# Two-layer three-branch trunk with sparse attention, convolution and Strassen-computed gates

A Trainium2 kernel in Tile, and a series of changes to it. Each change is traced through the code, then its result is given.

For each of two layers the kernel multiplies the normalised input, split into a high and a low F32R part, with column chunks of the weights; load_unit fetches a block, high and low split it, and three TensorE products per block gather in a PSUM accumulator. Generators kept in turns and stages (transposes, attention, convolution norm, mixtures) are advanced between blocks by background. Gate values are Tanh results stored in the DRAM tiles gates[b], some by early_steps and some by the strassen generators listed in FAST, save the last pair of FAST, whose results stay on chip in kept_res. The generator combine runs the remaining projections and the three output products, while RATES decides how many strassen steps are traced after each of its yields, and fetch finishes a strassen whose gates are needed. Tile derives all waits from the traced accesses and gives a slot to a new tile only after the accesses of the old one.

## The inputs

The reference program's inputs, by name, type and shape:

~~~text
x: float32 [1, 256, 2048]
norm_w: float32 [2, 2048]
w_in: float32 [2, 2048, 18064]
conv_w: float32 [2, 31, 1, 1024]
conv_b: float32 [2, 1024]
conv_ln_w: float32 [2, 1024]
conv_ln_b: float32 [2, 1024]
w_a_out: float32 [2, 1024, 2048]
w_b_out: float32 [2, 1024, 2048]
w_c_out: float32 [2, 1024, 2048]
w_out: float32 [2, 2048, 2048]
final_norm_w: float32 [2048]
~~~

## The kernel

This version passes the check below. Parts that the changes do not touch are left out, as marked.

~~~python
from contextlib import ExitStack, nullcontext
from functools import partial
import concourse.bass as bass
import concourse.tile as tile
from concourse import mybir
from concourse._compat import with_exitstack
F32 = mybir.dt.float32
F32R = mybir.dt.float32r
U16 = mybir.dt.uint16
AF = mybir.ActivationFunctionType
ALU = mybir.AluOpType
AX = mybir.AxisListType
P = 128
S = 256
NT = S // P
D = 2048
KD = D // P
CW = 1024
KC = CW // P
DEPTH = 2
NH = 8
NIH = 16
TOPK = 64
TAPS = 31
PRE = 2
URGENT = 10 ** 6
EPS = 1e-6
NEG = -1e30
TAKEN = -3e38
RATES = (1.85, 1.85, 1.8, 1.9)
TURN = (8, 8)
EARLY = (4, 6)
LATE = (6, 6)
MERGED = ((3, 7), (3, 6), (3, 5))
FAST = ((2, 0), (0, 0), (0, 1))
SCALE = float(128 ** -0.5)
WI_SCALE = float(16 ** -0.5 * 128 ** -0.5)
O_QA, O_KA, O_VA, O_ZA = 0, 1024, 1280, 1536
O_QI, O_KI, O_WI = 2560, 4608, 4736
O_UA, O_UG, O_ZB = 4752, 5776, 6800
O_QC, O_KC, O_VC, O_ZC, O_G = 7824, 8848, 9872, 10896, 11920
P_CW, P_CB, P_LW, P_LB, P_END = 0, 248, 256, 264, 272
C_NW, C_X, C_ID, C_ONE, C_CB, C_SM, C_UP, C_COS, C_SIN, C_PR = (
    0, 32, 544, 672, 800, 1056, 1184, 1312, 1568, 1824)
C_END = C_PR + DEPTH * P_END
@with_exitstack
def trunk(ctx: ExitStack, tc: tile.TileContext, x, xt, w_in, w_a, w_b, w_c, w_out,
          fnw, consts, out):
    nc = tc.nc
    cp = ctx.enter_context(tc.tile_pool(name="consts", bufs=1))
    wp = ctx.enter_context(tc.tile_pool(name="weights", bufs=1))
    sp = ctx.enter_context(tc.tile_pool(name="slots", bufs=1))
    tp = ctx.enter_context(tc.tile_pool(name="temps", bufs=1))
    dp = ctx.enter_context(tc.tile_pool(name="scratch", bufs=1, space=bass.MemoryType.DRAM))
    ap = ctx.enter_context(tc.tile_pool(name="acc", bufs=2, space=bass.MemoryType.PSUM))
    mp = ctx.enter_context(tc.tile_pool(name="mm", bufs=2, space=bass.MemoryType.PSUM))
    cst = cp.tile([P, C_END], F32, name="cst")
    xin = x.rearrange("(t p) d -> p t d", p=P)
    first = [None]
    def queued():
        return tc.issue_after(first[0].ins) if first[0] is not None else nullcontext()
    idle = tp.tile([P, P], F32, tag="dg", bufs=1, name="idle")
    nc.vector.memset(idle, 0.0)
    eps = cp.tile([P, 1], F32, name="eps")
    nc.vector.memset(eps, EPS)
    ident = cst[:, C_ID:C_ID + P]
    upper = cst[:, C_UP:C_UP + P]
    ones = cst[:, C_ONE:C_ONE + P]
    upper_r, ones_r = (cp.tile([P, P], F32R, name=n) for n in ("upper_r", "ones_r"))
    def heads(a, n):
        return a.unsqueeze(1).to_broadcast([a.shape[0], n, a.shape[-1]])
# ... lines 72 to 76 left out
    uid = [0]
    def nm(s):
        uid[0] += 1
        return f"{s}_{uid[0]}"
    def slot(dt=F32):
        return sp.tile([P, KC, S], dt, tag="s8", bufs=12, name=nm("s8"))
    def big():
        return [slot(), slot()]
    def at(b, k):
        return b[k // KC][:, k % KC, :]
    def parts(n, own=()):
        own = list(own)
        return own + [slot(F32R).rearrange("p (k w) t -> p k w t", w=2) for _ in range(n // 4 - len(own))]
    def part(b, i, k, n=1, ts=slice(0, S)):
        return b[k // 4][:, k % 4:k % 4 + n, i, ts]
    def hi(b, k, n=1, ts=slice(0, S)):
        return part(b, 0, k, n, ts)
    def lo(b, k, n=1, ts=slice(0, S)):
        return part(b, 1, k, n, ts)
    def split_at(b, k, n, src, ts=slice(0, S)):
        split(hi(b, k, n, ts), lo(b, k, n, ts), src)
    def mm_tile():
        return mp.tile([P, 1024], F32, tag="mm", name=nm("mm"))
    def acc_tile():
        return ap.tile([P, 2, 512], F32, tag="acc", name=nm("acc"))
    def t4(dt=F32):
        return tp.tile([P, 1024], dt, tag="t4", bufs=8, name=nm("t4"))
    def ev():
        return tp.tile([P, 512], F32, tag="ev", bufs=3, name=nm("ev"))
    def small(w=16, bufs=8):
        return tp.tile([P, w], F32, tag=f"sm{w}", bufs=bufs, name=nm("sm"))
    waiting = []
    count = [0]
    stages = []
    def advance(e):
        try:
            e[1] = count[0] + next(e[0])
        except StopIteration:
            (stages if e in stages else turns).remove(e)
    turns = []
    def background(mm):
        for es in (turns, [e for e in stages if e[2]()][:wide[0]]):
            due = sorted((e for e in es if e[1] <= count[0]), key=lambda e: (e[3], e[1]))
            for e in due[:pace[0]]:
                with tc.issue_after(mm.ins), tc.issue_after(lows[0].ins), tc.issue_after(highs[0].ins):
                    advance(e)
    def settle():
        while turns:
            advance(turns[0])
    def words(slots):
        if slots:
            both = sp.tile([P, 4096], U16, tag="s8", bufs=12, name=nm("s8"))
            return both[:, :2048], both[:, 2048:]
        return tuple(tp.tile([P, 2048], U16, tag="t4", bufs=8, name=nm("t4")) for _ in range(2))
    def turn_in(src, dst, then=None, slots=True, turn=TURN, early=False):
        own, cols = words(slots)
        rows = own.rearrange("p (t w d) -> p t w d", t=NT, w=2)
        s16 = src.bitcast(U16).rearrange("p t (d w) -> p t d w", w=2)
        with tc.high_priority():
            for i in range(2):
                nc.scalar.copy(rows[:, :, i, :], s16[:, :, :, i])
        def steps():
            yield turn[0]
            with tc.high_priority() if turn in MERGED else nullcontext():
                for t in range(NT):
                    nc.sync.dma_start(cols.rearrange("p (g t) -> p g t", g=8)[:, :, t * P:(t + 1) * P],
                                      own[:, t * 1024:(t + 1) * 1024], transpose=True)
            yield turn[1]
            halves_ = cols.rearrange("p (w f t) -> p w f t", w=2, f=4)
            into = own.bitcast(F32).rearrange("p (f t) -> p f t", f=4) if dst is None else dst
            d16 = into.bitcast(U16).rearrange("p f (t w) -> p f t w", w=2)
            bound = turn == LATE or turn in MERGED
            with tc.issue_after(lows[0].ins) if bound else nullcontext(), tc.high_priority() if bound else nullcontext():
                nc.vector.tensor_copy(d16[:, :, :, 1], halves_[:, 1])
            with tc.issue_after(highs[0].ins) if bound else nullcontext(), tc.high_priority() if bound else nullcontext():
                (nc.vector.tensor_copy if early else nc.scalar.copy)(d16[:, :, :, 0], halves_[:, 0])
            more = None
            if dst is None:
                more = then(into, cols.bitcast(F32).rearrange("p (f t) -> p f t", f=4))
            elif then is not None:
                more = then()
            if hasattr(more, "send"):
                yield from more
        entry = [steps(), count[0], lambda: True, 0]
        turns.append(entry)
        advance(entry)
        return entry
    def start(gen, ready=lambda: True, rank=0):
        stages.append([gen, 0, ready, rank])
        return stages[-1]
    def finish():
        while stages:
            advance(stages[0])
    every = [1]
    pace = [1]
    wide = [2]
    sums = []
    def add_taps():
        while sums:
            sums.pop(0)()
    def drain(after):
        with tc.issue_after(after.ins):
            add_taps()
        if waiting and waiting[0][0] <= 0 and count[0] % every[0] == 0:
            with tc.issue_after(highs[0].ins):
                for f in waiting.pop(0)[1]:
                    f()
        for it in waiting:
            it[0] -= 1
    def flush():
        while waiting:
            for f in waiting.pop(0)[1]:
                f()
            add_taps()
        add_taps()
    newest = [None]
    landed = [None]
    lows = [None]
    highs = [None]
    def paced(dst, src):
        mark, copy = small(3, 12), small(5, 4)
        with tc.high_priority():
            nc.scalar.copy(mark, landed[0][:, 0, 0:3])
        seen = nc.gpsimd.tensor_copy(copy[:, :3], mark)
        with tc.issue_after(seen.ins):
            nc.gpsimd.dma_start(dst, src)
    def operands(shape):
        return tuple(wp.tile(shape, F32R, tag=t, bufs=3, name=nm(t)) for t in ("wh", "wl"))
    def load_unit(w, k0, kn, segs, dst=None):
        n = sum(c for _, c in segs)
        raw = wp.tile([P, kn, n], F32, tag="raw", bufs=6, name=nm("raw"))
        if dst is None:
            dst = operands([P, kn, n])
        count[0] += 1
        with tc.high_priority():
            o = 0
            for c0, c in segs:
                src = w[k0 * P:(k0 + kn) * P, c0:c0 + c].rearrange("(k p) c -> p k c", p=P)
                rows = slice(0, P)
                if count[0] == 2:
                    nc.scalar.dma_start(raw[:64, :, o:o + c], src[:64])
                    rows = slice(64, P)
                with queued():
                    dma = nc.sync.dma_start(raw[rows, :, o:o + c], src[rows])
                if count[0] <= 9:
                    first[0] = dma
                o += c
            if count[0] == 9:
                with queued():
                    first[0] = nc.sync.dma_start(cst[:, C_ID:], consts[:, C_ID:])
        return (raw, *dst)
    def high(u):
        with tc.high_priority():
            highs[0] = nc.scalar.copy(u[1], u[0])
        landed[0] = u[1].bitcast(F32)
    def low(u):
        with tc.high_priority():
            sub = nc.vector.tensor_sub(u[2], u[0], u[1].bitcast(F32))
        lows[0] = sub
        drain(sub)
    def unit(*args, **kw):
        u = load_unit(*args, **kw)
        high(u)
        low(u)
        return u[1:]
    def mult(o, lhsT, rhs, start, stop):
        newest[0] = nc.tensor.matmul(o, lhsT, rhs, start=start, stop=stop, skip_group_check=True)
        return newest[0]
    def chunk_T(w, c0, n, act, nk, t0=0):
        acc = acc_tile()
        nf = n // P
        nt = S - t0
        ku = min(8, 1024 // n)
        for k0 in range(0, nk, ku):
# ... lines 251 to 256 left out
            for k in range(ku):
                for f in range(nf):
                    mm = mult(acc[:, f, :nt], wl[:, k, f * P:(f + 1) * P], hi(act, k0 + k)[:, 0, t0:],
                              False, k0 + k == nk - 1)
            background(mm)
        return acc[:, :nf, :2 * nt]
    def total(acc, dst):
        with tc.high_priority():
            nt = acc.shape[2] // 2
            nc.scalar.copy(dst, acc[:, :, nt:])
            nc.vector.tensor_add(dst, acc[:, :, :nt], dst)
    def summed(acc):
        nf = acc.shape[1]
        v = ev()[:, :nf * acc.shape[2] // 2]
        v3 = v.rearrange("p (f t) -> p f t", f=nf)
        total(acc, v3)
        return v, v3
    def chunk_first(act, units):
        acc = acc_tile()
        for k0 in range(0, KD, 2):
            ks, between = units(k0)
# ... lines 278 to 280 left out
            for m, (n, (k, w_)) in enumerate(order):
                if m == len(ks) and between:
                    between()
                i, j = ((0, 0), (1, 0), (0, 1))[n]
                for t in range(NT):
                    mm = mult(acc[:, t, :], part(act, i, k)[:, 0, t * P:(t + 1) * P], w_[j],
                              k == 0 and n == 0, k == KD - 1 and n == 2)
            background(mm)
        return acc
    def token_products(accs, n, w_, act, k0, ku, nk, ts):
        for i, j in ((0, 0), (1, 0), (0, 1)):
            for t, acc in zip(ts, accs):
                for k in range(ku):
                    a = part(act, i, k0 + k, 1, slice(t * P, (t + 1) * P))[:, 0, :]
                    mm = mult(acc[:, :n], a, w_[j][:, k, :], k0 + k == 0 and i == 0 and j == 0,
                              k0 + k == nk - 1 and j == 1)
        return mm
    def chunk_steps(w, segs, act, nk, ku=2, whole=False):
        acc = acc_tile()
        n = sum(c for _, c in segs)
        accs = [acc[:, t, :] for t in range(NT)]
        for k0 in range(0, nk, ku):
            background(token_products(accs, n, unit(w, k0, ku, segs), act, k0, ku, nk, range(NT)))
            yield
        return acc if whole else accs
    def chunk_W(w, c0, act):
        acc = acc_tile()
        for k0 in range(0, KD, 2):
            background(token_products([acc[:, t, :] for t in range(NT)], 512, unit(w, k0, 2, [(c0, 512)]), act, k0, 2, KD,
                                      range(NT)))
        return acc
    def chunk_N(*args, **kw):
        steps = chunk_steps(*args, **kw)
        while True:
            try:
                next(steps)
            except StopIteration as e:
                return e.value
    def rsqrt_mean(ssum, n, buf=None):
        w_ = ssum.shape[-1]
        if buf is None:
            buf = small(8)[:, :4 * w_]
        if not isinstance(buf, tuple):
            buf = tuple(buf[:, i * w_:(i + 1) * w_] for i in range(4))
        r, m, a, b = buf
        with tc.high_priority(offset=URGENT):
            nc.scalar.activation(r, ssum, AF.Sqrt, scale=1.0 / n, bias=eps)
            nc.vector.tensor_scalar(m, ssum, 1.0 / n, EPS, op0=ALU.mult, op1=ALU.add)
            nc.vector.reciprocal(r, r)
            nc.vector.tensor_mul(a, r, r)
            nc.vector.scalar_tensor_tensor(b, m, -0.5, a, op0=ALU.mult, op1=ALU.mult)
            nc.vector.scalar_tensor_tensor(r, b, 1.5, r, op0=ALU.add, op1=ALU.mult)
        return r
    def warm_sqrt():
        d = small(1, 2)
        tc.keep_in_program_order(nc.scalar.activation(d, eps, AF.Sqrt))
    def diag_cols(r):
        dg = tp.tile([P, S], F32, tag="dg", bufs=1, name=nm("dg"))
        with tc.high_priority(offset=URGENT):
            for t in range(NT):
                nc.vector.tensor_scalar(dg[:, t * P:(t + 1) * P], ident, r[:, t:t + 1], None, op0=ALU.mult)
        return dg
    def split(h, l, src):
        nc.scalar.copy(h, src)
        nc.vector.tensor_sub(l, src, h.bitcast(F32))
    def pair(n):
        return tuple(tp.tile([P, n], F32R, tag=t, bufs=2, name=nm(t)) for t in ("ph", "pl"))
    def rope(acc, dst, halves=None):
        a, a3 = summed(acc)
        nh, nt = a3.shape[1:]
        dst = a3 if dst is None else dst
# ... lines 352 to 361 left out
    def complete(e):
        while e in stages or e in turns:
            advance(e)
    def gate_steps(c0, o, b, w, hx, done, park=None, slots=(True, True), turn=TURN, need=(), ks=(0, 4)):
        def gated(k, z, v):
            for e in need:
                complete(e)
            nc.scalar.activation(v, z, AF.Silu)
            yield 1
            nc.vector.scalar_tensor_tensor(z, v, 0.5, o[:, k:k + 4, :], op0=ALU.mult, op1=ALU.mult)
            yield 1
            if park is None:
                b.extend(parts(4))
                h_, l_ = hi(b, k, 4), lo(b, k, 4)
            else:
                h_, l_ = v.bitcast(F32R), z.bitcast(F32R)
            nc.scalar.copy(h_, z)
            yield 1
            nc.vector.tensor_sub(l_, z, h_.bitcast(F32))
            if park is not None:
                for i, v_ in enumerate((h_, l_)):
                    nc.gpsimd.dma_start(park[:, k:k + 4, i], v_)
        for k in ks:
            a = yield from chunk_steps(w, [(c0 + k * P, 512)], hx, KD, whole=True)
            done.append(turn_in(a, None, partial(gated, k), slots[k // 4], turn))
    def gate(*args, **kw):
        done = []
        for _ in gate_steps(*args, done, **kw):
            pass
        return done
# ... lines 392 to 406 left out
    def x_squares(xc, ssq, q, ts, offset=URGENT):
        n = xc[0].shape[-1]
        sq = ev()
        with tc.high_priority(offset=offset):
            for xt, t in zip(xc, ts):
                nc.scalar.activation(sq[:, :n], xt, AF.Square, accum_out=ssq[:, t, q:q + 1])
    def x_turn(xc, ps=None, k0=0, k1=4):
        if ps is None:
            ps = mm_tile().rearrange("p (k t) -> p k t", t=S)
        for kk in range(k0, k1):
            for i in range(NT):
                nc.tensor.transpose(ps[:, kk, i * P:(i + 1) * P], xc[:, i, kk * P:(kk + 1) * P], ident)
        return ps
    def x_parts(ps, xn, k, nw, n):
        xT, ux = xn
        xs = xT[k // KC][:, k % KC:k % KC + n, :]
        nc.vector.tensor_mul(xs, ps, nw[:, k:k + n].unsqueeze(2).to_broadcast([P, n, S]))
        split_at(ux, k, n, xs)
    def ssq_total(ssq):
        s = small(2)[:, :ssq.shape[1]]
        with tc.high_priority(offset=URGENT):
            nc.vector.reduce_sum(s, ssq, axis=AX.X)
        return s
    x1 = dp.tile([NT, P, D], F32, name="x1")
    parked = [dp.tile([P, KC, 2, S], F32R, name=f"parked{b}") for b in range(3)]
    gates = [dp.tile([NT, P, D], F32, name=f"gates{b}") for b in range(3)]
    xn = (big(), parts(KD))
    def load_x(k):
        with tc.high_priority(offset=URGENT), queued():
            dma = nc.sync.dma_start(xn[0][k // KC][:, k % KC:k % KC + 2, :], xt[:, k:k + 2, :])
        first[0] = dma
# ... lines 438 to 443 left out
    for layer in range(DEPTH):
# ... lines 445 to 449 left out
        rb = tp.tile([P, S], F32, tag="rb", bufs=1, name=nm("rb"))
        seg = [[(O_UG, 512)], [(O_UA, 512)]]
        with tc.manual_schedule(engines={nc.vector.engine}), ExitStack() as order:
            def x_pair(k, xT=xT, layer=layer):
                if layer == 0 and k == 0:
                    return cst[:, C_X:C_ID].rearrange("p (k t) -> p k t", k=2)
                return xT[k // KC][:, k % KC:k % KC + 2, :]
            def scale_x(i):
                k = i * 2
                xs = x_pair(k)
                if layer:
                    nc.vector.tensor_mul(xs, xs, heads(rb, 2))
                else:
                    for j in range(2):
                        nc.vector.scalar_tensor_tensor(xs[:, j, :], xs[:, j, :], nw[:, k + j:k + j + 1], rb,
                                                       op0=ALU.mult, op1=ALU.mult)
                nc.scalar.copy(hi(hx, k, 2), xs)
            def low_x(i):
                k = i * 2
                xs = x_pair(k)
                nc.vector.tensor_sub(lo(hx, k, 2), xs, hi(hx, k, 2).bitcast(F32))
            def spread(v):
                rps = mm_tile()
                with tc.high_priority(offset=URGENT), tc.issue_after(newest[0].ins):
                    nc.tensor.matmul(rps[:, :S], ones, v, start=True, stop=True)
                nc.scalar.copy(rb, rps[:, :S])
            def roots(v):
                rps = mm_tile()
                with tc.high_priority(offset=URGENT), tc.issue_after(newest[0].ins):
                    for t in range(NT):
                        nc.tensor.matmul(rps[:, t:t + 1], v[:, t * P:(t + 1) * P], ones[:, :1], start=True, stop=True)
                state["r"] = rsqrt_mean(rps[:, :NT], D)
                state["dg"] = diag_cols(state["r"])
# ... lines 483 to 500 left out
            def load(n=1):
                for _ in range(n):
                    if todo:
                        loaded.append(load_unit(w, *todo.pop(0)))
            def convert(n=1):
                for _ in range(n):
                    if loaded:
                        u = loaded.pop(0)
                        high(u)
                        low(u)
                        ready.append(u)
            def advance_units(k0):
                load()
                convert()
                return next_unit(k0), None
            def next_unit(k0):
                _, wh, wl = ready.pop(0)
                return [(k0 + k, (wh[:, k, :], wl[:, k, :])) for k in range(wh.shape[1])]
            state = {}
            def x_high(k):
                for j in range(k, k + 2):
                    nc.scalar.activation(hi(ux, j)[:, 0, :], x_pair(k)[:, j - k, :], AF.Copy, scale=nw[:, j:j + 1])
            def x_low(k):
                for j in range(k, k + 2):
                    nc.vector.scalar_tensor_tensor(lo(ux, j)[:, 0, :], x_pair(k)[:, j - k, :], nw[:, j:j + 1],
                                                   hi(ux, j)[:, 0, :].bitcast(F32), op0=ALU.mult, op1=ALU.subtract)
# ... lines 527 to 540 left out
            def step(k):
                x_high(k)
                high(loaded[0])
                x_low(k)
                for n in range(2 if k == 2 else 1):
                    if n:
                        high(loaded[0])
                    low(loaded[0])
                    ready.append(loaded.pop(0))
                for q in {4: (0,), 6: (2, 4), 8: (6,), 10: (8,), 12: (10, 12), 14: (14,)}.get(k, ()):
                    x_square(q)
# ... lines 552 to 569 left out
                    def between():
                        step(2)
                        load_x(6)
                        load()
# ... lines 574 to 586 left out
            def start_1(k0):
                if k0 == 2:
                    x_parts(x_turn(tail), xn, 12, nw, 4)
                if k0 == 14:
                    state["r"] = rsqrt_mean(ssq_total(ssq), D)
                    state["dg"] = diag_cols(state["r"])
                return advance_units(k0)
# ... lines 594 to 612 left out
        for j in range(2):
# ... lines 614 to 628 left out
            def begin(j=j, yT=yT, cv=cv, pr=pr):
                for q in reversed(range(TAPS)):
                    waiting.append([4, [partial(taps, yT, cv, pr, j * 4, q)]])
                    if q % 8 == 0:
                        waiting.append([4, []])
            turn_in(u, yT[:, j * 4:j * 4 + 4, :], begin, turn=(TURN, EARLY)[j == 0], early=True)
        qcT = slot()
# ... lines 636 to 647 left out
        def diag(b):
            return (b[:, :512].rearrange("p (h t) -> p h t", h=2)[:, :, 0:P],
                    b[:, 512:768].rearrange("p (h t) -> p h t", h=2))
# ... lines 651 to 708 left out
        ki = tp.tile([P, 2 * S], F32R, tag="ki", bufs=1, name=nm("ki")).rearrange("p (i c t) -> p i c t", i=2, c=1)
# ... lines 710 to 769 left out
        def chosen(sc, bs, cb):
            for n in range(TOPK // 8):
                m8 = small(8)[-sc.shape[0]:]
                nc.vector.max(m8, sc)
                nc.vector.match_replace(sc, m8, sc, TAKEN)
                if n % 2:
                    yield 1
            nc.vector.tensor_scalar(bs, sc, -2e38, NEG, op0=ALU.is_gt, op1=ALU.mult)
            nc.vector.tensor_tensor(bs, bs, cb, op=ALU.min)
        def early(b, j):
            for _ in early_steps(b, j):
                pass
        three = ((0, 0), (0, 1), (1, 0))
        def index_near(qa2=qa2, ki=ki, wp_=wp_, bias=bias):
            cb = cst[:, C_CB + P:C_CB + S]
            sc = tp.tile([P, S], F32, tag="sc", bufs=2, name=nm("sc"))
            bs = tp.tile([P, S], F32, tag="bias", bufs=2, name=nm("bias"))
# ... lines 787 to 811 left out
        def index_far(qb2=qb2, ki=ki, wi=wi, bias=bias):
            cb = cst[:, C_CB:C_CB + S]
            sc = tp.tile([P, S], F32, tag="sc", bufs=2, name=nm("sc"))
            bs = tp.tile([P, S], F32, tag="bias", bufs=2, name=nm("bias"))
# ... lines 816 to 834 left out
        start(index_near())
        def early_steps(b, j):
            a = yield from chunk_steps(w, [(O_G + b * D + j * 512, 512)], hx, KD)
            sg_ = t4().rearrange("p (t d) -> p t d", t=NT)
            with tc.high_priority():
                for t in range(NT):
                    nc.scalar.activation(sg_[:, t, :], a[t], AF.Tanh, scale=0.5)
            nc.gpsimd.dma_start(gates[b][:, :, j * 512:(j + 1) * 512].rearrange("t p d -> p t d"), sg_)
        def attend(t, c, qaT=qaT, kaT=kaT, va=va, bias=bias):
# ... lines 844 to 885 left out
            for s in range(t + 1):
                for i, (u, v) in enumerate(((va[0], ph), (va[0], pl), (va[1], ph))):
                    nc.tensor.matmul(po[:, :512], u[:, s, c * P:(c + 1) * P], v[:, s * 512:(s + 1) * 512],
                                     start=s == 0 and i == 0, stop=s == t and i == 2)
            nc.scalar.copy(qaT[:, c * 4:c * 4 + 4, ts_], po[:, :512].rearrange("p (h t) -> p h t", h=4))
        sparse = []
        for t in range(NT):
            for c in range(2):
                sparse.append(start(attend(t, c), lambda t=t, bias=bias: t in bias))
        def conv_norm(cv=cv, pr=pr):
            work = t4()
            ph_ = pair(512)[0]
            def fold(w_, first, second):
                w4 = w_.rearrange("p (c t) -> p c t", c=4)
                nc.vector.tensor_add(w4, first, second)
                nc.vector.tensor_add(w_[:, :512], w_[:, :512], w_[:, 512:])
                nc.vector.tensor_add(w_[:, :S], w_[:, :S], w_[:, S:2 * S])
                h, l = ph_[:, :S], ph_[:, S:2 * S]
                nc.scalar.activation(h, w_[:, :S], AF.Copy, scale=1.0 / CW)
                nc.vector.scalar_tensor_tensor(l, w_[:, :S], 1.0 / CW, h.bitcast(F32), op0=ALU.mult, op1=ALU.subtract)
            def means():
                ps = mm_tile()
                for i in range(2):
                    nc.tensor.matmul(ps[:, :S], ones_r, ph_[:, i * S:(i + 1) * S], start=i == 0, stop=i == 1)
                return ps
            fold(work, cv[:, :4, :], cv[:, 4:, :])
            yield 5
            ps = means()
            sq = [t4().rearrange("p (c t) -> p c t", c=4) for _ in range(2)]
            for i in range(2):
                cs = cv[:, i * 4:i * 4 + 4, :]
                nc.vector.tensor_sub(cs, cs, heads(ps[:, :S], 4))
                nc.scalar.activation(sq[i], cs, AF.Square)
                yield 1
            fold(work, *sq)
            yield 5
            vs = means()
            r = rsqrt_mean(vs[:, :S], 1, t4())
            for i in range(2):
                cs = cv[:, i * 4:i * 4 + 4, :]
                yield 1
                nc.vector.tensor_mul(cs, cs, heads(r, 4))
                yield 1
                for c in range(4):
                    cc = i * 4 + c
                    lw, lb = pr[:, P_LW + cc:P_LW + cc + 1], pr[:, P_LB + cc:P_LB + cc + 1]
                    nc.scalar.activation(cs[:, c, :], cs[:, c, :], AF.Silu, bias=lb, scale=lw)
        normed = start(conv_norm(), lambda: not waiting and not sums, 1)
        for j in range(4):
            pace[0] = 1 + j // 2
            early(1, j)
        mix = [slot(F32R).rearrange("p a b -> p (a b)").rearrange("p (k i t) -> p k i t", k=KC, i=2)
               for _ in range(4)]
        def mixtures():
            for h in range(2):
                f = []
                for u in range(2):
                    v = t4().rearrange("p (k t) -> p k t", k=4)
                    nc.vector.tensor_add(v, hx[2 * u + h][:, :, 0, :].bitcast(F32), hx[2 * u + h][:, :, 1, :].bitcast(F32))
                    f.append(v)
                (a11, a21), (a12, a22) = ((v[:, :, :P], v[:, :, P:]) for v in f)
                m1, m2 = (t4().rearrange("p (n k t) -> p n k t", n=2, k=4) for _ in range(2))
                yield 1
                for n, (o, x_, y_, op) in enumerate((
                        (m1[:, 0], a21, a22, ALU.subtract), (m1[:, 1], m1[:, 0], a11, ALU.subtract),
                        (m2[:, 0], a12, m1[:, 1], ALU.add), (m2[:, 1], a11, a21, ALU.subtract))):
                    nc.vector.tensor_tensor(o, x_, y_, op=op)
                    split(mix[n][:, 4 * h:4 * h + 4, 0, :], mix[n][:, 4 * h:4 * h + 4, 1, :], o)
                    yield 1
        start(mixtures(), rank=1)
        gated = {2: gate(O_ZC, qcT, [], w, hx, park=parked[2], slots=(True, False))}
        gated[0] = []
        za = gate_steps(O_ZA, qaT, [], w, hx, gated[0], park=parked[0], slots=(False, False), turn=LATE, need=sparse)
        for _ in range(KC):
            next(za)
        gb = []
        fast = FAST
        gated[1] = []
        zb = gate_steps(O_ZB, cv, gb, w, hx, gated[1], slots=(False, False), turn=LATE, need=[normed])
        flush()
        finish()
        pace[0], wide[0] = 1, 2
        mg = [v.rearrange("p a b -> p (a b)").rearrange("p (j t d) -> p j t d", j=2, t=NT) for v in big()]
        def turn(j, mg=mg):
            yield 3
            ps = mm_tile().rearrange("p (k t) -> p k t", t=S)
            for kk in range(4):
                for t in range(NT):
                    nc.tensor.transpose(ps[:, kk, t * P:(t + 1) * P], mg[j // 2][:, j % 2, t, kk * P:(kk + 1) * P],
                                        ident)
            mx[j], = parts(4)
            with tc.high_priority():
                split_at(mx, j * 4, 4, ps)
        mx = [None] * 4
        def turned(j, z, v):
            split_at(mx, j * 4, 4, z)
        back = []
        def unpark(b):
            for e in gated[b]:
                complete(e)
            g = parts(KC)
            back[:0] = [partial(paced, g[k // 4][:, k % 4], parked[b][:, k]) for k in range(KC)]
            return g
        kind = [0]
        def combine():
            kind[0] = 2
            yield from za
            yield from zb
            yield from early_steps(2, 2)
            for e in gated[1]:
                complete(e)
            gx = gb
            for n, b in enumerate((1, 2, 0)):
                if n == 1:
                    kind[0] = 3
                    gx = unpark(2)
                    yield from early_steps(2, 3)
                if n == 2:
                    gx = ahead
                kind[0] = min(n, 1)
                for j in range(4):
                    if n == 1 and j == 3:
                        ahead = unpark(0)
                    need = (b, j // 2) if (b, j // 2) in fast else None
                    if need != fast[-1]:
                        sg_ = t4().rearrange("p (t d) -> p t d", t=NT)
                        fetch(need, partial(paced, sg_, gates[b][:, :, j * 512:(j + 1) * 512].rearrange("t p d -> p t d")))
                    y = yield from chunk_steps((w_a, w_b, w_c)[b][layer], [(j * 512, 512)], gx, KC, whole=True)
                    if need == fast[-1]:
                        sg_ = fetch(need, lambda: kept_res[j % 2])
                    with tc.high_priority():
                        dst = mg[j // 2][:, j % 2]
                        if n == 0:
                            nc.vector.scalar_tensor_tensor(dst, sg_, 1.0, y, op0=ALU.add, op1=ALU.mult)
                        else:
                            nc.vector.scalar_tensor_tensor(sg_, sg_, 1.0, y, op0=ALU.add, op1=ALU.mult)
                            if n == 1:
                                nc.gpsimd.dma_start(dst, sg_, accum_op=ALU.add)
                            else:
                                nc.vector.tensor_add(dst, dst, sg_)
                    if n == 2 and j < 3:
                        mx[j], = parts(4)
                        turn_in(mg[j // 2][:, j % 2], None, partial(turned, j), False, MERGED[j])
                    elif n == 2:
                        start(turn(j))
        kept_res = []
        def fetch(need, f):
            while need is not None and any(g == need for g, _ in fast_):
                advance_fast()
            if need is not None and need != fast[-1]:
                while back:
                    back.pop(0)()
            return f()
        def mixed(n):
            return lambda i, k: mix[n][:, k, i, :]
        def plain(t, k0):
            return lambda i, k: part(hx, i, k0 + k, 1, slice(t * P, (t + 1) * P))[:, 0, :]
        def product(o, act, u, w_, onto=False):
            for n, (i, j) in enumerate(((0, 0), (1, 0), (0, 1))):
                for k in range(2):
                    mult(o, act(i, 2 * u + k), w_[j][:, k, :], u == 0 and n == 0 and k == 0 and not onto,
                         u == 3 and n == 2 and k == 1)
        def summands(a_, b_, op=ALU.add, dst=None):
            o = t4().rearrange("p (k c) -> p k c", k=2) if dst is None else dst
            with tc.high_priority(), tc.issue_after(lows[0].ins):
                nc.vector.tensor_tensor(o, a_, b_, op=op)
            return o
        def halves(src):
            u = (src, *operands([P, 2, 512]))
            high(u)
            low(u)
            return u[1:]
        def strassen(b, jj):
            c0 = O_G + b * D + jj * 1024
            kept = []
            pa, pb = mm_tile(), mm_tile()
            o1, o5, o6, o7 = pa[:, :512], pa[:, 512:], pb[:, :512], pb[:, 512:]
            def block(k0, c, u):
                return load_unit(w, k0 + 2 * u, 2, [(c0 + c, 512)], dst=(None, None))[0]
            def firsts(u):
                pair_ = block(0, 0, u), block(0, 512, u)
                return *pair_, summands(*pair_)
            b11, b12, s5 = firsts(0)
            yield 1
            for u in range(4):
                product(o1, plain(0, 0), u, halves(b11))
                yield 1
                product(o5, mixed(0), u, halves(s5))
                b22 = block(KC, 512, u)
                s6 = tp.tile([P, 1024], F32, tag=("ph", "pl")[u % 2], bufs=2, name=nm("s6")).rearrange(
                    "p (k c) -> p k c", k=2)
                summands(s5, b22, dst=s6)
                kept.append(s6)
                yield 2
                product(o6, mixed(1), u, halves(s6))
                s7 = summands(b12, b22)
                yield 2
                product(o7, mixed(3), u, halves(s7))
                if u < 3:
                    b11, b12, s5 = firsts(u + 1)
                yield 2
            res = [t4().rearrange("p (t d) -> p t d", t=NT) for _ in range(2)]
            c11, c21, c12, c22 = (r[:, t, :] for r in res for t in range(NT))
            with tc.high_priority():
                nc.scalar.copy(c11, o1)
                nc.vector.tensor_add(c21, o6, c11)
                nc.vector.tensor_add(c22, o7, c21)
                nc.vector.tensor_sub(c22, o5, c22)
                nc.scalar.activation(c22, c22, AF.Tanh, scale=0.5)
            yield 3
            for u in range(4):
                b21 = block(KC, 0, u)
                product(o1, plain(0, KC), u, halves(b21), True)
                s4 = summands(kept[u], b21, dst=kept[u])
                yield 1
                product(o7, plain(1, KC), u, halves(s4), True)
                yield 2
                product(o5, mixed(2), u, halves(block(KC, 512, u)), True)
                yield 1
            with tc.high_priority():
                nc.scalar.activation(c11, o1, AF.Tanh, scale=0.5)
                nc.vector.tensor_sub(c12, o5, c21)
                nc.vector.tensor_add(c21, o7, c21)
                nc.scalar.activation(c12, c12, AF.Tanh, scale=0.5)
                nc.scalar.activation(c21, c21, AF.Tanh, scale=0.5)
            if (b, jj) == fast[-1]:
                kept_res.extend(res)
                return
            for q in range(2):
                j = jj * 2 + q
                back.extend(partial(paced, gates[b][t, :, j * 512:(j + 1) * 512], res[q][:, t, :])
                            for t in range(NT))
            yield 3
        fast_ = [((b, jj), strassen(b, jj)) for b, jj in fast]
        def advance_fast():
            try:
                return next(fast_[0][1])
            except StopIteration:
                fast_.pop(0)
                return 0
        owed = 0
        for _ in combine():
            owed += RATES[kind[0]]
            for _ in range(2):
                if back:
                    back.pop(0)()
            while owed >= 0 and fast_:
                owed -= advance_fast()
        last = layer == DEPTH - 1
        warm_sqrt()
        if last:
            ssq = small(10).rearrange("p (t j) -> p t j", t=NT)
            xf = [slot(), slot()]
            xfr = [v.rearrange("p a b -> p (a b)") for v in xf]
            fw = slot()
            fwr = fw.rearrange("p a b -> p (a b)")
            nc.sync.dma_start(fwr, fnw.partition_broadcast(P))
        else:
            ssq = small(8).rearrange("p (t j) -> p t j", t=NT)
            xn = (big(), parts(KD))
        nwn = cst[:, C_NW + (DEPTH - 1) * KD:C_NW + DEPTH * KD]
        def residual(c0, n):
            xc = t4()[:, :NT * n].rearrange("p (t d) -> p t d", t=NT)
            if layer == 0:
                nc.sync.dma_start(xc, xin[:, :, c0:c0 + n])
            else:
                nc.sync.dma_start(xc, x1[:, :, c0:c0 + n].rearrange("t p d -> p t d"))
            return xc
        def emit_x(xc, accs, q, c0, ts):
# ... lines 1155 to 1158 left out
            if last:
                sq = ev()
                for t in ts:
                    with tc.high_priority(offset=URGENT):
                        nc.scalar.activation(sq[:, :n], xc[:, t, :], AF.Square, accum_out=ssq[:, t, q:q + 1])
                    nc.vector.tensor_mul(xfr[t][:, c0:c0 + n], xc[:, t, :], fwr[:, c0:c0 + n])
            else:
                x_squares([xc[:, t, :] for t in ts], ssq, q, ts)
                if q < 3:
                    turn_in(xc, None, lambda z, v: x_parts(z, xn, c0 // P, nwn, 4), False, MERGED[2])
        def store_x(xc, c0):
            if not last:
                n = xc.shape[-1]
                nc.scalar.dma_start(x1[:, :, c0:c0 + n].rearrange("t p d -> p t d"), xc)
        for q in range(3 if last else 4):
            c0 = q * 512
            tail = residual(c0, 512)
# ... lines 1176 to 1222 left out
def kernel(x, norm_w, w_in, conv_w, conv_b, conv_ln_w, conv_ln_b, w_a_out, w_b_out, w_c_out, w_out,
# ... lines 1224 to 1227 left out
    def col(a, k):
        return np.asarray(a).reshape(DEPTH, k, P).transpose(2, 0, 1)
# ... lines 1230 to 1239 left out
    for name, a in ins.items():
        a = np.ascontiguousarray(a)
        arrays[f"in_{name}_dram"] = a
        args.append(nc.dram_tensor(f"in_{name}_dram", a.shape, mybir.dt.from_np(a.dtype), kind="ExternalInput").ap())
    args.append(nc.dram_tensor("out_0_dram", (S, D), F32, kind="ExternalOutput").ap())
# ... lines 1245 to 1249 left out
~~~

## The check

Each version is built for the chip and then run in the instruction-level simulator with its race detector on. The run must end, and the outputs must be finite and agree with the reference within bounds. A version can fail by a data race (a PSUM bank conflict among them), a semaphore race, a deadlock, NaN or inf, wrong values, a read of memory that it has not written, or a refusal by the build. The simulator fills memory that was never written with NaN and refuses most reads of bytes that still belong to an earlier tile. Tile gives a tile its slot at its first write; tiles of one tag take their slots in the order in which the code first writes them, while other ready work may be reordered; a deadlock over slots is found when the kernel is built.

## Change 1, to the kernel above

~~~diff
--- before.py
+++ after.py
@@ -27,12 +27,12 @@
 EPS = 1e-6
 NEG = -1e30
 TAKEN = -3e38
-RATES = (1.85, 1.85, 1.8, 1.9)
+RATES = (2.35, 2.35, 2.35, 2.35)
 TURN = (8, 8)
 EARLY = (4, 6)
 LATE = (6, 6)
 MERGED = ((3, 7), (3, 6), (3, 5))
-FAST = ((2, 0), (0, 0), (0, 1))
+FAST = ((2, 0), (2, 1), (0, 0), (0, 1))
 SCALE = float(128 ** -0.5)
 WI_SCALE = float(16 ** -0.5 * 128 ** -0.5)
 O_QA, O_KA, O_VA, O_ZA = 0, 1024, 1280, 1536
@@ -52,7 +52,7 @@
     sp = ctx.enter_context(tc.tile_pool(name="slots", bufs=1))
     tp = ctx.enter_context(tc.tile_pool(name="temps", bufs=1))
     dp = ctx.enter_context(tc.tile_pool(name="scratch", bufs=1, space=bass.MemoryType.DRAM))
-    ap = ctx.enter_context(tc.tile_pool(name="acc", bufs=2, space=bass.MemoryType.PSUM))
+    ap = ctx.enter_context(tc.tile_pool(name="acc", bufs=1, space=bass.MemoryType.PSUM))
     mp = ctx.enter_context(tc.tile_pool(name="mm", bufs=2, space=bass.MemoryType.PSUM))
     cst = cp.tile([P, C_END], F32, name="cst")
     xin = x.rearrange("(t p) d -> p t d", p=P)
@@ -97,8 +97,14 @@
         split(hi(b, k, n, ts), lo(b, k, n, ts), src)
     def mm_tile():
         return mp.tile([P, 1024], F32, tag="mm", name=nm("mm"))
+    turn_of = [0]
+    lent = [None]
     def acc_tile():
-        return ap.tile([P, 2, 512], F32, tag="acc", name=nm("acc"))
+        turn_of[0] = 1 - turn_of[0] if lent[0] is None else 1 - lent[0]
+        return ap.tile([P, 2, 512], F32, tag=("acc", "acd")[turn_of[0]], name=nm("acc"))
+    def lend():
+        lent[0] = 1 - turn_of[0]
+        return ap.tile([P, 2, 512], F32, tag=("acc", "acd")[lent[0]], name=nm("acc"))[:, 0, :]
     def t4(dt=F32):
         return tp.tile([P, 1024], dt, tag="t4", bufs=8, name=nm("t4"))
     def ev():
@@ -193,13 +199,13 @@
     landed = [None]
     lows = [None]
     highs = [None]
-    def paced(dst, src):
+    def paced(dst, src, **kw):
         mark, copy = small(3, 12), small(5, 4)
         with tc.high_priority():
             nc.scalar.copy(mark, landed[0][:, 0, 0:3])
         seen = nc.gpsimd.tensor_copy(copy[:, :3], mark)
         with tc.issue_after(seen.ins):
-            nc.gpsimd.dma_start(dst, src)
+            nc.gpsimd.dma_start(dst, src, **kw)
     def operands(shape):
         return tuple(wp.tile(shape, F32R, tag=t, bufs=3, name=nm(t)) for t in ("wh", "wl"))
     def load_unit(w, k0, kn, segs, dst=None):
@@ -301,7 +307,7 @@
         accs = [acc[:, t, :] for t in range(NT)]
         for k0 in range(0, nk, ku):
             background(token_products(accs, n, unit(w, k0, ku, segs), act, k0, ku, nk, range(NT)))
-            yield
+            yield k0 + ku == nk
         return acc if whole else accs
     def chunk_W(w, c0, act):
         acc = acc_tile()
@@ -931,7 +937,7 @@
                     lw, lb = pr[:, P_LW + cc:P_LW + cc + 1], pr[:, P_LB + cc:P_LB + cc + 1]
                     nc.scalar.activation(cs[:, c, :], cs[:, c, :], AF.Silu, bias=lb, scale=lw)
         normed = start(conv_norm(), lambda: not waiting and not sums, 1)
-        for j in range(4):
+        for j in range(2):
             pace[0] = 1 + j // 2
             early(1, j)
         mix = [slot(F32R).rearrange("p a b -> p (a b)").rearrange("p (k i t) -> p k i t", k=KC, i=2)
@@ -990,8 +996,12 @@
         def combine():
             kind[0] = 2
             yield from za
+            yield from early_steps(1, 2)
+            yield from early_steps(1, 3)
+            finish()
+            pace[0], wide[0] = 1, 2
             yield from zb
-            yield from early_steps(2, 2)
+            mg.extend(v.rearrange("p a b -> p (a b)").rearrange("p (j t d) -> p j t d", j=2, t=NT) for v in big())
             for e in gated[1]:
                 complete(e)
             gx = gb
@@ -999,7 +1009,6 @@
                 if n == 1:
                     kind[0] = 3
                     gx = unpark(2)
-                    yield from early_steps(2, 3)
                 if n == 2:
                     gx = ahead
                 kind[0] = min(n, 1)
@@ -1104,9 +1113,7 @@
                 yield 1
             with tc.high_priority():
                 nc.scalar.activation(c11, o1, AF.Tanh, scale=0.5)
-                nc.vector.tensor_sub(c12, o5, c21)
                 nc.vector.tensor_add(c21, o7, c21)
-                nc.scalar.activation(c12, c12, AF.Tanh, scale=0.5)
                 nc.scalar.activation(c21, c21, AF.Tanh, scale=0.5)
             if (b, jj) == fast[-1]:
                 kept_res.extend(res)
@@ -1124,13 +1131,16 @@
                 fast_.pop(0)
                 return 0
         owed = 0
-        for _ in combine():
+        for ends in combine():
             owed += RATES[kind[0]]
             for _ in range(2):
                 if back:
                     back.pop(0)()
-            while owed >= 0 and fast_:
-                owed -= advance_fast()
+            if not stages:
+                least = 2 if ends and lent[0] is not None else 0
+                while (owed >= 0 or least > 0) and fast_:
+                    least -= 1
+                    owed -= advance_fast()
         last = layer == DEPTH - 1
         warm_sqrt()
         if last:
~~~

This change adds (2, 1) to FAST, raises RATES, alternates accumulators between "acc" and "acd", moves early_steps(1, 2) and (1, 3) into combine, drops early_steps(2, 2) and (2, 3), and edits strassen's closing arithmetic. Two things are to be checked: whether every chunk of gates[1] and gates[2] is written before combine fetches it, and whether all four quadrants of res are written before they are read.

The loop `for j in range(2)` traces early(1, 0) and early(1, 1), and combine runs early_steps(1, 2) and early_steps(1, 3) before its loop over n, so all 2048 columns of gates[1] are stored before b = 1 is fetched. For gates[2], FAST now holds (2, 0) and (2, 1), 1024 columns each. fetch calls advance_fast until the needed pair has gone and then empties back, so these stores are traced before the load.

The names c11, c21, c12, c22 are res[0][:, 0], res[0][:, 1], res[1][:, 0] and res[1][:, 1]. The block after the first loop writes c11, c21 and c22. The closing block used to write c12 with tensor_sub and Tanh; both lines are gone, and only c11 and c21 are written there. The sum in o5 is never read again.

When (2, 0) ends, back receives four paced stores. The third, for q = 1 and t = 0, reads res[1][:, 0, :]. No instruction of this tile wrote that half of its "t4" slot, so the DMA reads bytes of the slot's earlier tile.

Verdict: it reads memory that it has not written, or goes out of bounds.

Result: the version read memory that it had not written, or went out of bounds.

~~~text
RuntimeError: Attempt to read data for sbuf tensor t4_932_5316 (id: 878) accessed memory that's potentially conflicting with
  - t4_772_4538 (line 136, id: 730)
~~~

## Change 2, to the kernel above

~~~diff
--- before.py
+++ after.py
@@ -52,7 +52,7 @@
     sp = ctx.enter_context(tc.tile_pool(name="slots", bufs=1))
     tp = ctx.enter_context(tc.tile_pool(name="temps", bufs=1))
     dp = ctx.enter_context(tc.tile_pool(name="scratch", bufs=1, space=bass.MemoryType.DRAM))
-    ap = ctx.enter_context(tc.tile_pool(name="acc", bufs=2, space=bass.MemoryType.PSUM))
+    ap = ctx.enter_context(tc.tile_pool(name="acc", bufs=1, space=bass.MemoryType.PSUM))
     mp = ctx.enter_context(tc.tile_pool(name="mm", bufs=2, space=bass.MemoryType.PSUM))
     cst = cp.tile([P, C_END], F32, name="cst")
     xin = x.rearrange("(t p) d -> p t d", p=P)
@@ -97,8 +97,14 @@
         split(hi(b, k, n, ts), lo(b, k, n, ts), src)
     def mm_tile():
         return mp.tile([P, 1024], F32, tag="mm", name=nm("mm"))
+    turn_of = [0]
+    lent = [None]
     def acc_tile():
-        return ap.tile([P, 2, 512], F32, tag="acc", name=nm("acc"))
+        turn_of[0] = 1 - turn_of[0] if lent[0] is None else 1 - lent[0]
+        return ap.tile([P, 2, 512], F32, tag=("acc", "acd")[turn_of[0]], name=nm("acc"))
+    def lend():
+        lent[0] = 1 - turn_of[0]
+        return ap.tile([P, 2, 512], F32, tag=("acc", "acd")[lent[0]], name=nm("acc"))[:, 0, :]
     def t4(dt=F32):
         return tp.tile([P, 1024], dt, tag="t4", bufs=8, name=nm("t4"))
     def ev():
@@ -301,7 +307,7 @@
         accs = [acc[:, t, :] for t in range(NT)]
         for k0 in range(0, nk, ku):
             background(token_products(accs, n, unit(w, k0, ku, segs), act, k0, ku, nk, range(NT)))
-            yield
+            yield k0 + ku == nk
         return acc if whole else accs
     def chunk_W(w, c0, act):
         acc = acc_tile()
@@ -931,7 +937,7 @@
                     lw, lb = pr[:, P_LW + cc:P_LW + cc + 1], pr[:, P_LB + cc:P_LB + cc + 1]
                     nc.scalar.activation(cs[:, c, :], cs[:, c, :], AF.Silu, bias=lb, scale=lw)
         normed = start(conv_norm(), lambda: not waiting and not sums, 1)
-        for j in range(4):
+        for j in range(2):
             pace[0] = 1 + j // 2
             early(1, j)
         mix = [slot(F32R).rearrange("p a b -> p (a b)").rearrange("p (k i t) -> p k i t", k=KC, i=2)
~~~

This change alternates accumulators between tags "acc" and "acd", adds an uncalled lend, makes chunk_steps yield a flag, and shortens the loop over early(1, j) to two passes. Two things are to be checked: whether each "acc" or "acd" tile is read out before the next tile of its tag is written, and whether all four column chunks of gates[1] are written before combine fetches them.

lent[0] stays None, because no printed line calls lend, so acc_tile flips turn_of[0] at each call and the previous tile of a tag is two calls old. early_steps reads its accumulator with Tanh, gate_steps hands it to turn_in, which traces its two nc.scalar.copy at once, and combine reads y before the next chunk_steps. Tile holds the slot until those reads end. The flag yielded by chunk_steps is dropped by `for _ in combine()`. This place holds.

Each early(1, j) stores 512 columns of gates[1]. With `for j in range(2)` these are columns 0 to 1023. combine calls early_steps only for (2, 2) and (2, 3), which store to gates[2], and FAST has no pair with b = 1, so no strassen stores there either. Columns 1024 to 2047 of this DRAM tile have no writer.

In combine n = 0 takes b = 1. At j = 2, need is None, so fetch calls paced at once and loads gates[1][:, :, 1024:1536] into sg_. Memory never written holds NaN, so every element of that chunk is NaN, and scalar_tensor_tensor would carry it into mg.

Verdict: it produces NaN or inf.

Result: the version produced NaN or inf.

~~~text
NonfiniteError: gates1_87 has 131072 nan elements, 100%
~~~

## Change 3, to the kernel above

~~~diff
--- before.py
+++ after.py
@@ -27,7 +27,7 @@
 EPS = 1e-6
 NEG = -1e30
 TAKEN = -3e38
-RATES = (1.85, 1.85, 1.8, 1.9)
+RATES = (1.7, 1.7, 1.7, 1.75)
 TURN = (8, 8)
 EARLY = (4, 6)
 LATE = (6, 6)
@@ -52,7 +52,7 @@
     sp = ctx.enter_context(tc.tile_pool(name="slots", bufs=1))
     tp = ctx.enter_context(tc.tile_pool(name="temps", bufs=1))
     dp = ctx.enter_context(tc.tile_pool(name="scratch", bufs=1, space=bass.MemoryType.DRAM))
-    ap = ctx.enter_context(tc.tile_pool(name="acc", bufs=2, space=bass.MemoryType.PSUM))
+    ap = ctx.enter_context(tc.tile_pool(name="acc", bufs=1, space=bass.MemoryType.PSUM))
     mp = ctx.enter_context(tc.tile_pool(name="mm", bufs=2, space=bass.MemoryType.PSUM))
     cst = cp.tile([P, C_END], F32, name="cst")
     xin = x.rearrange("(t p) d -> p t d", p=P)
@@ -97,8 +97,14 @@
         split(hi(b, k, n, ts), lo(b, k, n, ts), src)
     def mm_tile():
         return mp.tile([P, 1024], F32, tag="mm", name=nm("mm"))
+    turn_of = [0]
+    lent = [None]
     def acc_tile():
-        return ap.tile([P, 2, 512], F32, tag="acc", name=nm("acc"))
+        turn_of[0] = 1 - turn_of[0] if lent[0] is None else 1 - lent[0]
+        return ap.tile([P, 2, 512], F32, tag=("acc", "acd")[turn_of[0]], name=nm("acc"))
+    def lend():
+        lent[0] = 1 - turn_of[0]
+        return ap.tile([P, 2, 512], F32, tag=("acc", "acd")[lent[0]], name=nm("acc"))[:, 0, :]
     def t4(dt=F32):
         return tp.tile([P, 1024], dt, tag="t4", bufs=8, name=nm("t4"))
     def ev():
@@ -193,13 +199,13 @@
     landed = [None]
     lows = [None]
     highs = [None]
-    def paced(dst, src):
+    def paced(dst, src, **kw):
         mark, copy = small(3, 12), small(5, 4)
         with tc.high_priority():
             nc.scalar.copy(mark, landed[0][:, 0, 0:3])
         seen = nc.gpsimd.tensor_copy(copy[:, :3], mark)
         with tc.issue_after(seen.ins):
-            nc.gpsimd.dma_start(dst, src)
+            nc.gpsimd.dma_start(dst, src, **kw)
     def operands(shape):
         return tuple(wp.tile(shape, F32R, tag=t, bufs=3, name=nm(t)) for t in ("wh", "wl"))
     def load_unit(w, k0, kn, segs, dst=None):
@@ -301,7 +307,7 @@
         accs = [acc[:, t, :] for t in range(NT)]
         for k0 in range(0, nk, ku):
             background(token_products(accs, n, unit(w, k0, ku, segs), act, k0, ku, nk, range(NT)))
-            yield
+            yield k0 + ku == nk
         return acc if whole else accs
     def chunk_W(w, c0, act):
         acc = acc_tile()
@@ -1059,7 +1065,10 @@
             c0 = O_G + b * D + jj * 1024
             kept = []
             pa, pb = mm_tile(), mm_tile()
-            o1, o5, o6, o7 = pa[:, :512], pa[:, 512:], pb[:, :512], pb[:, 512:]
+            o1, o7, o5, o6 = pa[:, :512], pa[:, 512:], pb[:, :512], pb[:, 512:]
+            o3 = lend()
+            def place(k0, c, u):
+                return w[(k0 + 2 * u) * P:(k0 + 2 * u + 2) * P, c0 + c:c0 + c + 512].rearrange("(k p) c -> p k c", p=P)
             def block(k0, c, u):
                 return load_unit(w, k0 + 2 * u, 2, [(c0 + c, 512)], dst=(None, None))[0]
             def firsts(u):
@@ -1075,11 +1084,14 @@
                 s6 = tp.tile([P, 1024], F32, tag=("ph", "pl")[u % 2], bufs=2, name=nm("s6")).rearrange(
                     "p (k c) -> p k c", k=2)
                 summands(s5, b22, dst=s6)
-                kept.append(s6)
                 yield 2
                 product(o6, mixed(1), u, halves(s6))
                 s7 = summands(b12, b22)
                 yield 2
+                product(o3, mixed(2), u, halves(b22))
+                kept.append(s6)
+                paced(s6, place(KC, 0, u), accum_op=ALU.add)
+                yield 1
                 product(o7, mixed(3), u, halves(s7))
                 if u < 3:
                     b11, b12, s5 = firsts(u + 1)
@@ -1089,24 +1101,21 @@
             with tc.high_priority():
                 nc.scalar.copy(c11, o1)
                 nc.vector.tensor_add(c21, o6, c11)
-                nc.vector.tensor_add(c22, o7, c21)
-                nc.vector.tensor_sub(c22, o5, c22)
+                nc.vector.tensor_sub(c12, o5, c21)
+                nc.vector.tensor_sub(c22, c12, o7)
+                nc.vector.tensor_add(c12, o3, c12)
                 nc.scalar.activation(c22, c22, AF.Tanh, scale=0.5)
+                nc.scalar.activation(c12, c12, AF.Tanh, scale=0.5)
+            lent[0] = None
             yield 3
             for u in range(4):
-                b21 = block(KC, 0, u)
-                product(o1, plain(0, KC), u, halves(b21), True)
-                s4 = summands(kept[u], b21, dst=kept[u])
-                yield 1
-                product(o7, plain(1, KC), u, halves(s4), True)
-                yield 2
-                product(o5, mixed(2), u, halves(block(KC, 512, u)), True)
+                product(o1, plain(0, KC), u, halves(block(KC, 0, u)), True)
+                yield 1
+                product(o7, plain(1, KC), u, halves(kept[u]), True)
                 yield 1
             with tc.high_priority():
                 nc.scalar.activation(c11, o1, AF.Tanh, scale=0.5)
-                nc.vector.tensor_sub(c12, o5, c21)
                 nc.vector.tensor_add(c21, o7, c21)
-                nc.scalar.activation(c12, c12, AF.Tanh, scale=0.5)
                 nc.scalar.activation(c21, c21, AF.Tanh, scale=0.5)
             if (b, jj) == fast[-1]:
                 kept_res.extend(res)
@@ -1124,13 +1133,16 @@
                 fast_.pop(0)
                 return 0
         owed = 0
-        for _ in combine():
+        for ends in combine():
             owed += RATES[kind[0]]
             for _ in range(2):
                 if back:
                     back.pop(0)()
-            while owed >= 0 and fast_:
-                owed -= advance_fast()
+            if True:
+                least = 2 if ends and lent[0] is not None else 0
+                while (owed >= 0 or least > 0) and fast_:
+                    least -= 1
+                    owed -= advance_fast()
         last = layer == DEPTH - 1
         warm_sqrt()
         if last:
~~~

This change lends strassen an accumulator o3 for the mixed(2) product, finishes c12 and c22 early, and adds the b21 block into s6 by an accumulating DMA through paced. Two things are to be checked: whether that DMA lands after halves(s6) has read s6 and before halves(kept[u]) reads it, and whether the lent tile never shares its slot with a live tile from acc_tile.

In each u, summands writes s6, and halves(s6) reads it twice, by nc.scalar.copy in high and nc.vector.tensor_sub in low. Only then is `paced(s6, place(KC, 0, u), accum_op=ALU.add)` traced. It issues from GpSimd, where the Trainium skill's page "DMA: Bandwidth & Descriptors" puts accumulation. Tile makes the DMA wait for both reads, and halves(kept[u]), traced in the second loop, wait for the DMA. One append per u and two "ph" plus two "pl" slots keep all four tiles, so kept[u] is s5 + b22 + b21.

lend takes tag 1 - turn_of[0], the one the current chunk does not use, and acc_tile then stays on 1 - lent[0]. The lent tag's last tile is an earlier chunk or an earlier o3. A chunk's reads, in turn_in, early_steps or combine, are traced before the next acc_tile. o3 is last read by `nc.vector.tensor_add(c12, o3, c12)`, and `lent[0] = None` comes after it, so a chunk returns to that tag only behind this read. c12 holds o5 - c21 + o3, its complete sum.

Verdict: it passes the check.

Result: the version passed the check.

## Change 4, on top of change 3

~~~diff
--- before.py
+++ after.py
@@ -1115,7 +1115,9 @@
                 yield 1
             with tc.high_priority():
                 nc.scalar.activation(c11, o1, AF.Tanh, scale=0.5)
+                nc.vector.tensor_sub(c12, o5, c21)
                 nc.vector.tensor_add(c21, o7, c21)
+                nc.scalar.activation(c12, c12, AF.Tanh, scale=0.5)
                 nc.scalar.activation(c21, c21, AF.Tanh, scale=0.5)
             if (b, jj) == fast[-1]:
                 kept_res.extend(res)
~~~

This change adds to strassen's closing block a tensor_sub that writes c12 from o5 and c21, and a Tanh activation on c12. Two things are to be checked: whether pb, which holds o5, can stay live until the closing block without a deadlock over "mm" slots, and whether c12 leaves strassen as the Tanh of the complete sum for its quadrant.

pa and pb take both "mm" slots. The added read of o5 keeps pb until the closing block. The second loop asks only for "raw", "wh" and "wl" tiles. advance_fast drives fast_[0] alone, so the next strassen writes its pa and pb after this closing block is traced. finish() has emptied stages before combine, and start(turn(j)) comes at n = 2, j = 3, after fetch has run the last strassen at j = 2. Nothing that pb's release needs waits for an "mm" slot, so no circle forms.

o5 receives only product(o5, mixed(0), u, halves(s5)). The mixed(2) product goes to o3, and the block after the first loop forms c12 as o5 - c21, adds o3 and applies Tanh. That c12 is complete.

The closing block now runs `nc.vector.tensor_sub(c12, o5, c21)` again. c21 is still o6 + c11 there, so c12 is overwritten with o5 - c21 alone, and the new Tanh is taken of a sum without o3. The stores of res[1][:, 0, :] and kept_res follow, so token rows 0 to 127 get false gates in every second 512-column chunk that strassen computes.

Verdict: it gives wrong values.

Result: the version gave wrong values.

~~~text
output 0 (1, 256, 2048): relative error 5.094e-01 (under 2e-2 is asked for); farthest at (0, 25, 450): -5.688379287719727 for 3.6415822505950928
~~~

## Change 5, on top of change 3

~~~diff
--- before.py
+++ after.py
@@ -1084,6 +1084,7 @@
                 s6 = tp.tile([P, 1024], F32, tag=("ph", "pl")[u % 2], bufs=2, name=nm("s6")).rearrange(
                     "p (k c) -> p k c", k=2)
                 summands(s5, b22, dst=s6)
+                kept.append(s6)
                 yield 2
                 product(o6, mixed(1), u, halves(s6))
                 s7 = summands(b12, b22)
~~~

This change adds a kept.append(s6) in strassen's first loop, directly after summands writes s6, beside the append that follows the o3 product. Two things are to be checked: whether kept[u] in the second loop is the s6 of block u, and whether each s6 keeps its "ph" or "pl" slot until its last read.

The first loop runs u = 0 to 3. Each pass now appends s6 twice, once after `summands(s5, b22, dst=s6)` and once after product(o3, mixed(2), u, halves(b22)). Both appends store the same tile, so kept has eight entries: the tiles of u = 0, 0, 1, 1, 2, 2, 3, 3. The second loop indexes kept[u] with u = 0 to 3 and gets the tiles of blocks 0, 0, 1 and 1.

The product onto o7 pairs plain(1, KC) for block u with that tile. For u = 0 it is right. For u = 1 it uses block 0, and for u = 2 and 3 it uses block 1. The sums of blocks 2 and 3, completed by the accumulating DMA, are never read.

The slots hold: tags "ph" and "pl" have two buffers each for four tiles, and Tile keeps each until its last traced access, so every read finds written data. The fault stays numeric. The closing `nc.vector.tensor_add(c21, o7, c21)` takes the mixed-up o7, so c21, the gates of token rows 128 to 255 in the first 512 columns of each pair, is wrong.

Verdict: it gives wrong values.

Result: the version gave wrong values.

~~~text
output 0 (1, 256, 2048): relative error 4.561e-01 (under 2e-2 is asked for); farthest at (0, 238, 1574): -9.580621719360352 for -0.1408112794160843
~~~

## Change 6, on top of change 3

~~~diff
--- before.py
+++ after.py
@@ -27,12 +27,12 @@
 EPS = 1e-6
 NEG = -1e30
 TAKEN = -3e38
-RATES = (1.7, 1.7, 1.7, 1.75)
+RATES = (2.6, 2.6, 2.6, 2.6)
 TURN = (8, 8)
 EARLY = (4, 6)
 LATE = (6, 6)
 MERGED = ((3, 7), (3, 6), (3, 5))
-FAST = ((2, 0), (0, 0), (0, 1))
+FAST = ((2, 0), (2, 1), (0, 0), (0, 1))
 SCALE = float(128 ** -0.5)
 WI_SCALE = float(16 ** -0.5 * 128 ** -0.5)
 O_QA, O_KA, O_VA, O_ZA = 0, 1024, 1280, 1536
@@ -937,7 +937,7 @@
                     lw, lb = pr[:, P_LW + cc:P_LW + cc + 1], pr[:, P_LB + cc:P_LB + cc + 1]
                     nc.scalar.activation(cs[:, c, :], cs[:, c, :], AF.Silu, bias=lb, scale=lw)
         normed = start(conv_norm(), lambda: not waiting and not sums, 1)
-        for j in range(4):
+        for j in range(2):
             pace[0] = 1 + j // 2
             early(1, j)
         mix = [slot(F32R).rearrange("p a b -> p (a b)").rearrange("p (k i t) -> p k i t", k=KC, i=2)
@@ -959,6 +959,7 @@
                     split(mix[n][:, 4 * h:4 * h + 4, 0, :], mix[n][:, 4 * h:4 * h + 4, 1, :], o)
                     yield 1
         start(mixtures(), rank=1)
+        pace[0] = 2
         gated = {2: gate(O_ZC, qcT, [], w, hx, park=parked[2], slots=(True, False))}
         gated[0] = []
         za = gate_steps(O_ZA, qaT, [], w, hx, gated[0], park=parked[0], slots=(False, False), turn=LATE, need=sparse)
@@ -969,9 +970,7 @@
         gated[1] = []
         zb = gate_steps(O_ZB, cv, gb, w, hx, gated[1], slots=(False, False), turn=LATE, need=[normed])
         flush()
-        finish()
-        pace[0], wide[0] = 1, 2
-        mg = [v.rearrange("p a b -> p (a b)").rearrange("p (j t d) -> p j t d", j=2, t=NT) for v in big()]
+        mg = []
         def turn(j, mg=mg):
             yield 3
             ps = mm_tile().rearrange("p (k t) -> p k t", t=S)
@@ -996,8 +995,12 @@
         def combine():
             kind[0] = 2
             yield from za
+            yield from early_steps(1, 2)
+            yield from early_steps(1, 3)
+            finish()
+            pace[0], wide[0] = 1, 2
             yield from zb
-            yield from early_steps(2, 2)
+            mg.extend(v.rearrange("p a b -> p (a b)").rearrange("p (j t d) -> p j t d", j=2, t=NT) for v in big())
             for e in gated[1]:
                 complete(e)
             gx = gb
@@ -1005,7 +1008,6 @@
                 if n == 1:
                     kind[0] = 3
                     gx = unpark(2)
-                    yield from early_steps(2, 3)
                 if n == 2:
                     gx = ahead
                 kind[0] = min(n, 1)
@@ -1138,7 +1140,7 @@
             for _ in range(2):
                 if back:
                     back.pop(0)()
-            if True:
+            if not stages:
                 least = 2 if ends and lent[0] is not None else 0
                 while (owed >= 0 or least > 0) and fast_:
                     least -= 1
~~~

This change adds (2, 1) to FAST, raises RATES, moves two early_steps calls, finish() and the filling of mg into combine, drops two others, and holds strassen back while stages is non-empty. Two things are to be checked: whether the strassen steps owed by then can run without a deadlock over "t4" and "mm" slots, and whether every gates[1] and gates[2] chunk is written before its fetch.

`if not stages:` keeps the strassen loop shut until mixtures has written mix and no stage is left. If stages empties only at finish(), the first zb yield finds 8 + 8 + 8 + 1 = 25 yields times 2.6, or 65 units. One strassen costs 1 + 32 + 3 + 8 + 3 = 47, so the first one and at least 18 units of the second are traced in one go. The first one's pa and pb hold both "mm" slots, but their last reads, pb's in the block after the first loop and pa's in the closing block, precede the second pair's first write, and turn starts only at n = 2, j = 3, after fetch has drained fast_.

In "t4", s5 is last read before s7 is written, and s7 before the next s5, so one such tile is live. With two res tiles awaiting their stores and at most four from the two za turns, 7 of 8 slots are needed.

gates[1] gets early(1, 0), early(1, 1), then early_steps(1, 2) and early_steps(1, 3) ahead of the loop over n. gates[2] gets (2, 0) and (2, 1), which fetch runs to the end before emptying back and loading.

Verdict: it passes the check.

Result: the version passed the check.

## Change 7, to the kernel above

~~~diff
--- before.py
+++ after.py
@@ -52,7 +52,7 @@
     sp = ctx.enter_context(tc.tile_pool(name="slots", bufs=1))
     tp = ctx.enter_context(tc.tile_pool(name="temps", bufs=1))
     dp = ctx.enter_context(tc.tile_pool(name="scratch", bufs=1, space=bass.MemoryType.DRAM))
-    ap = ctx.enter_context(tc.tile_pool(name="acc", bufs=2, space=bass.MemoryType.PSUM))
+    ap = ctx.enter_context(tc.tile_pool(name="acc", bufs=1, space=bass.MemoryType.PSUM))
     mp = ctx.enter_context(tc.tile_pool(name="mm", bufs=2, space=bass.MemoryType.PSUM))
     cst = cp.tile([P, C_END], F32, name="cst")
     xin = x.rearrange("(t p) d -> p t d", p=P)
@@ -97,8 +97,14 @@
         split(hi(b, k, n, ts), lo(b, k, n, ts), src)
     def mm_tile():
         return mp.tile([P, 1024], F32, tag="mm", name=nm("mm"))
+    turn_of = [0]
+    lent = [None]
     def acc_tile():
-        return ap.tile([P, 2, 512], F32, tag="acc", name=nm("acc"))
+        turn_of[0] = 1 - turn_of[0] if lent[0] is None else 1 - lent[0]
+        return ap.tile([P, 2, 512], F32, tag=("acc", "acd")[turn_of[0]], name=nm("acc"))
+    def lend():
+        lent[0] = 1 - turn_of[0]
+        return ap.tile([P, 2, 512], F32, tag=("acc", "acd")[lent[0]], name=nm("acc"))[:, 0, :]
     def t4(dt=F32):
         return tp.tile([P, 1024], dt, tag="t4", bufs=8, name=nm("t4"))
     def ev():
~~~

This change replaces the two-buffer "acc" tag with single-buffer tags "acc" and "acd", which acc_tile alternates, and defines a lend function that nothing printed calls. Two things are to be checked: whether each accumulator's reads are traced before acc_tile's next tile of the same tag is first written, and whether both tags fit in PSUM beside the two "mm" buffers.

turn_of[0] starts at 0 and lent[0] at None, so acc_tile returns "acd", "acc", "acd" and so on, and the previous tile of a tag is always two calls old. Its readers are traced by then: early_steps applies Tanh to a[t] right after its chunk, turn_in traces both nc.scalar.copy of its source when called, and combine reads y in scalar_tensor_tensor before the next chunk_steps. za pauses with a finished accumulator after `next(za)` has run KC times; when combine resumes it, turn_in copies that tile before the second chunk calls acc_tile. Tile makes a first write wait for those reads, and none of them is traced behind the write it blocks.

An accumulator is 2 x 512 F32 values, 4 KiB per partition, or two banks. Two tags with one buffer each take four banks, as the single tag with two buffers did. The "mm" tiles of 1024 F32 values take two banks each, four in all. The Trainium skill's page "PSUM — Partial Sum Buffer" gives eight banks of 2 KiB, so 4 + 4 fills PSUM exactly.

Verdict: it passes the check.

Result: the version passed the check.
